# A change to a kernel

A Trainium2 kernel in Tile for eight cores. Each change is traced through the code before it is run; then its result is given, and at the end why.

## The inputs

From the reference program:

~~~python
D_MODEL = 1024
BATCH = 1
SEQ = 1024
DEPTH = 2
GRID_W = 64
NUM_MIXERS = 2
HEAD_DIM = 64
MIX_WIDTH = D_MODEL
A_HEADS = MIX_WIDTH // HEAD_DIM
A_WIN_ROWS = 8
A_WIN_COLS = 16
B_Q_HEADS = MIX_WIDTH // HEAD_DIM
B_KV_HEADS = 4
B_QBLK = 128
ROPE_THETA = 10000.0
ROPE_SECTION = HEAD_DIM // 2
PLE_DIM = 256
NORM_EPS = 1e-6
kernel_name = "hybrid_natten_gqa_axial_rope_encoder"
_drawn_inputs = setup_float32
def setup_float32(seed: int = 0) -> dict:
    key = jax.random.key(0)
    ks = jax.random.split(key, 16)
    n_a = (DEPTH + NUM_MIXERS - 1) // NUM_MIXERS
    n_b = DEPTH // NUM_MIXERS
    kv_w = B_KV_HEADS * HEAD_DIM
    b_in_w = 2 * MIX_WIDTH + 2 * kv_w
    nrm = lambda k, shape, fan: jax.random.normal(k, shape, jnp.float32) * (fan ** -0.5)
    gain = lambda k, shape: 1.0 + 0.05 * jax.random.normal(k, shape, jnp.float32)
    return {
        "x": jax.random.normal(ks[0], (BATCH, SEQ, D_MODEL), jnp.float32),
        "p": jax.random.normal(ks[1], (DEPTH, BATCH, SEQ, PLE_DIM), jnp.float32),
        "norm_g": gain(ks[2], (DEPTH, D_MODEL)),
        "a_w_in": nrm(ks[3], (n_a, D_MODEL, 4 * MIX_WIDTH), D_MODEL),
        "a_rpb": 0.1 * jax.random.normal(ks[4], (n_a, A_HEADS, 2 * A_WIN_ROWS - 1, 2 * A_WIN_COLS - 1), jnp.float32),
        "a_w_out": nrm(ks[5], (n_a, MIX_WIDTH, D_MODEL), MIX_WIDTH),
        "b_w_in": nrm(ks[6], (n_b, D_MODEL, b_in_w), D_MODEL),
        "b_q_norm": gain(ks[7], (n_b, HEAD_DIM)),
        "b_k_norm": gain(ks[8], (n_b, HEAD_DIM)),
        "b_w_out": nrm(ks[9], (n_b, MIX_WIDTH, D_MODEL), MIX_WIDTH),
        "ple_norm_g": gain(ks[10], (DEPTH, D_MODEL)),
        "ple_w_gate": nrm(ks[11], (DEPTH, D_MODEL, D_MODEL), D_MODEL),
        "ple_w_proj": nrm(ks[12], (DEPTH, PLE_DIM, D_MODEL), PLE_DIM),
        "final_norm_g": gain(ks[13], (D_MODEL,)),
    }
def setup_float32(seed=0):
    import zlib
    import numpy as np
    out = dict(_drawn_inputs(seed))
    spreads = {}
    factors = {'norm_g': 7.064, 'a_rpb': 8.0, 'b_q_norm': 8.0, 'b_k_norm': 8.0, 'ple_norm_g': 122.44}
    for name, (base, spread) in spreads.items():
        noise = np.random.default_rng([zlib.crc32(name.encode()), seed]).standard_normal(out[name].shape)
        drawn = base * np.exp(spread * noise) if base else spread * noise
        out[name] = __import__('jax').numpy.asarray(drawn.astype(out[name].dtype))
    for name, factor in factors.items():
        out[name] = (out[name] * factor).astype(out[name].dtype)
    return out
def setup_inputs():
    return {k: jnp.asarray(v).astype(jnp.bfloat16) for k, v in setup_float32(0).items()}
~~~

## The kernel

This version passes the check below. Parts that the changes do not touch are left out, as marked.

~~~python
import numpy as np
import ml_dtypes
from concourse import mybir, bass
from concourse.libnrt import logical_to_physical_core_id, get_dma_mask_from_physical, CoreAddress
F32 = mybir.dt.float32
F32R = mybir.dt.float32r
F16 = mybir.dt.float16
BF16 = mybir.dt.bfloat16
ALU = mybir.AluOpType
ACT = mybir.ActivationFunctionType
AX = mybir.AxisListType
EPS = 1e-6
G8 = [list(range(8))]
NEG = 30000.0
def input_shard_spec():
    return {}
def to_rank0(arm):
    me = logical_to_physical_core_id(arm.logical, arm.node_id_4)
    ph = logical_to_physical_core_id(arm.logical - arm.logical % 8, arm.node_id_4)
    ca = CoreAddress.from_physical(ph)
    return ca.pnc, ca.rid, get_dma_mask_from_physical(me, ph)
def host_tables():
# ... lines 23 to 36 left out
    flip = np.kron(np.eye(2), np.eye(64)[::-1])
    consts = np.concatenate([eye, flip, cm, (cm - 1.0) * NEG], 1).astype(ml_dtypes.bfloat16)
    return rope, consts
def kernel(tc, ins, outs):
    nc = tc.nc
    out = outs[0]
    x = ins["x"][0]
    rope_np, consts_np = host_tables()
    rope_d = nc.inline_tensor(rope_np)
    consts_d = nc.inline_tensor(consts_np)
    rpb_pad = nc.dram_tensor("rpb_pad", [1088], BF16)
    pid = nc.sync.partition_id()
    own = bass.ds(pid * 128, 128)
    def pool(name, **kw):
        c = tc.sbuf_pool(name=name, bufs=1, **kw)
        return c, c.__enter__()
    wpc, wp = pool("wts")
    def ppool(name):
        c = tc.psum_pool(name=name, bufs=1)
        return c, c.__enter__()
    def bank(pl, tag, bufs, dt=F32, nb=1):
        return pl.tile([128, nb * 2048 // (4 if dt in (F32, F32R) else 2)], dt, name="pt_" + tag, tag=tag, bufs=bufs)
    def half(n):
        return slice(n * 512, (n + 1) * 512)
    cst = wp.tile([128, 384], BF16, name="cst")
    nc.scalar.dma_start(out=cst[:], in_=consts_d[:, :])
    idb, flip, cm01, cmneg = cst[:, 0:128], cst[:, 128:256], cst[:, 256:320], cst[:, 320:384]
    idh = wp.tile([128, 128], F16, name="idh")
    mhalf = wp.tile([128, 16], F32, name="mhalf")
    nc.gpsimd.memset(mhalf[:], -0.5)
    kTa = wp.tile([128, 8, 4, 128], F16, name="kTa")
    qTa = wp.tile([128, 16, 128], F16, name="qTa")
    Mz = wp.tile([128, 16, 66], BF16, name="Mz")
    Vl = wp.tile([128, 4, 65], F16, name="Vl")
    one2 = float(np.array([1.0, 1.0], np.float16).view(np.float32)[0])
    f32v = lambda a: a.bitcast(F32)
    nc.gpsimd.memset(f32v(kTa[64:128].rearrange("p a b c -> p (a b c)")), 0.0)
    nc.gpsimd.memset(f32v(kTa[64:65].rearrange("p a b c -> p (a b c)")), one2)
    nc.gpsimd.memset(f32v(qTa[64:128].rearrange("p a b -> p (a b)")), 0.0)
    nc.gpsimd.memset(f32v(Mz[:].rearrange("p a b -> p (a b)")), 0.0)
    nc.gpsimd.memset(Vl[:, :, 64:65], 1.0)
    aqc, aq = pool("aq", side="right")
    qT = aq.tile([128, 2, 1024], F32R, name="qT")
    nc.gpsimd.memset(qT[64:128, 0].bitcast(F32), 0.0)
    nc.gpsimd.memset(qT[0:64, 1].bitcast(F32), 0.0)
    kT = aq.tile([128, 1024], F32R, name="kT")
    V = aq.tile([128, 8, 2, 65], F16, name="V")
    nc.gpsimd.memset(V[:, :, :, 64:65], 1.0)
    G = aq.tile([128, 8, 128], F32, name="G")
    Bt = aq.tile([128, 2, 24 * 64], BF16, name="Bt")
    ogT = aq.tile([128, 8, 128], F16, name="ogT")
    rstd = wp.tile([128, 8], F32, name="rstd")
    hrstd = wp.tile([128, 8], F32, name="hrstd")
    ogr = wp.tile([128, 8, 128], F16, name="ogr")
    pac, pa = pool("pa")
    p1c, p1 = ppool("psA")
    x_sb = pa.tile([128, 8, 1024], BF16, name="x_sb")
    wb = pa.tile([128, 8, 4, 128], BF16, name="wb")
    wr = pa.tile([128, 8, 4, 128], F32R, name="wr")
    hT = pa.tile([128, 8, 1024], F32R, name="hT")
    def ld_x(t, e):
        e.dma_start(out=x_sb[:, t, :], in_=x[t * 128:(t + 1) * 128, :])
    def ld_w(s):
        nc.sync.dma_start(out=wb[:, :, s, :], in_=ins["a_w_in"][0].rearrange("(k p) n -> p k n", p=128)[:, :, bass.ds(pid * 128 + s * 1024, 128)])
    gts = wp.tile([128, 4, 8], BF16, name="gts")
    def ld_g(i, g_):
        nc.scalar.dma_start(out=gts[:, i, :], in_=g_.rearrange("(k p) -> p k", p=128), allow_slow_non_contiguous=True)
    ld_x(0, nc.sync)
    ld_x(1, nc.sync)
    ld_x(2, nc.scalar)
    ld_x(3, nc.scalar)
    ld_g(0, ins["norm_g"][0])
    ld_w(0)
    ld_w(1)
    for t in range(4, 8):
        ld_x(t, nc.sync)
    ld_w(2)
    ld_w(3)
    gA = wp.tile([128, 8], F32, name="gA")
    nc.gpsimd.tensor_copy(gA[:], gts[:, 0, :])
    nc.gpsimd.tensor_copy(idh[:], idb)
    flat = ins["a_rpb"][0].rearrange("h a b -> h (a b)")
    nc.sync.dma_start(out=rpb_pad[64:64 + 930].rearrange("(h c) -> h c", h=2), in_=flat[bass.ds(pid * 2, 2), :])
    nc.sync.dma_start(out=rpb_pad[0:64], in_=flat[0, 0:64])
    nc.sync.dma_start(out=rpb_pad[994:1088], in_=flat[0, 0:94])
    xo = wp.tile([128, 1024], BF16, name="xo")
    nc.sync.dma_start(out=xo[:], in_=x[own, :])
    Ur = pa.tile([128, 2, 14, 64], BF16, name="Ur")
    for h in range(2):
        for qr in range(2):
            base = 64 + 465 * h + (-6 - qr + 7) * 31 + 15 - 63
            nc.sync.dma_start(out=Ur[qr * 64:qr * 64 + 64, h], in_=bass.AP(rpb_pad, base, [[1, 64], [31, 14], [1, 64]]))
    wout = wp.tile([128, 8, 1024], BF16, name="wout", tag="wo")
    wpj, po, wg = [], [], []
    def load_ple(i):
        wpj.append(wp.tile([128, 2, 1024], BF16, name="wpj%d" % i))
        po.append(wp.tile([128, 256], BF16, name="po%d" % i))
        nc.sync.dma_start(out=wpj[i][:], in_=ins["ple_w_proj"][i].rearrange("(k p) n -> p k n", p=128))
        nc.sync.dma_start(out=po[i][:], in_=ins["p"][i, 0][own, :])
    def load_wg(i, tag):
        wg.append(wp.tile([128, 8, 1024], BF16, name="wg%d" % i, tag=tag))
        nc.sync.dma_start(out=wg[i][:], in_=ins["ple_w_gate"][i].rearrange("(k p) n -> p k n", p=128))
    load_ple(0)
    nc.sync.dma_start(out=wout[:], in_=ins["a_w_out"][0].rearrange("(k p) n -> p k n", p=128))
    for i, g_ in enumerate([ins["ple_norm_g"][0], ins["norm_g"][1], ins["ple_norm_g"][1]]):
        nc.sync.dma_start(out=gts[:, i + 1, :], in_=g_.rearrange("(k p) -> p k", p=128), allow_slow_non_contiguous=True)
    load_wg(0, "wg")
    tab = wp.tile([128, 128], F32, name="tab")
    nc.sync.dma_start(out=tab[:], in_=rope_d[own, :])
    qkg = wp.tile([128, 2, 64], BF16, name="qkg")
    nc.sync.dma_start(out=qkg[:, 0], in_=ins["b_q_norm"][0].partition_broadcast(128))
    nc.sync.dma_start(out=qkg[:, 1], in_=ins["b_k_norm"][0].partition_broadcast(128))
    gfin = wp.tile([128, 1024], BF16, name="gfin")
    nc.sync.dma_start(out=gfin[:], in_=ins["final_norm_g"][:].partition_broadcast(128))
    msc = tc.manual_schedule(engines={mybir.EngineType.PE, mybir.EngineType.Activation, mybir.EngineType.DVE})
    msc.__enter__()
    ss = pa.tile([128, 8], F32, name="ss")
    def x_tile(t):
        for kh in range(2):
            pt = bank(p1, "tp", 2, BF16)
            for j in range(4):
                nc.tensor.transpose(pt[:, j * 128:(j + 1) * 128], x_sb[:, t, (kh * 4 + j) * 128:(kh * 4 + j + 1) * 128], idb)
            dst = hT[:, kh * 4:kh * 4 + 4, t * 128:(t + 1) * 128]
            src = pt[:, 0:512].rearrange("p (a b) -> p a b", b=128)
            if kh == 0:
                nc.vector.tensor_copy(dst, src)
            else:
                nc.scalar.copy(dst, src)
    def ssq_tile(t):
        junk = pa.tile([128, 1024], BF16, name="junk", tag="junk%d" % (t % 2), bufs=1)
        if t % 2 == 0:
            nc.scalar.activation(out=junk[:], in_=x_sb[:, t, :], func=ACT.Square, accum_out=ss[:, t:t + 1])
        else:
            nc.vector.tensor_tensor_reduce(out=junk[:], in0=x_sb[:, t, :], in1=x_sb[:, t, :], scale=1.0, scalar=0.0,
                                           op0=ALU.mult, op1=ALU.add, accum_out=ss[:, t:t + 1])
    def wscale(k, s0, e):
        if e == 0:
            nc.vector.tensor_scalar(wr[:, k, s0:s0 + 2, :], wb[:, k, s0:s0 + 2, :], gA[:, k:k + 1], None, op0=ALU.mult)
        elif e == 1:
            nc.scalar.activation(out=wr[:, k, s0:s0 + 2, :], in_=wb[:, k, s0:s0 + 2, :], func=ACT.Copy, scale=gA[:, k:k + 1])
        else:
            nc.gpsimd.tensor_scalar(wr[:, k, s0:s0 + 2, :], wb[:, k, s0:s0 + 2, :], gA[:, k:k + 1], None, op0=ALU.mult)
    Rbc = pa.tile([128, 1024], F32, name="Rbc")
    pqk = {}
    def proj_qk(s, n):
        pq = bank(p1, "pq", 4)
        for k in range(8):
            nc.tensor.matmul(pq[:], lhsT=wr[:, k, s, :], rhs=hT[:, k, half(n)], start=(k == 0), stop=(k == 7))
        pqk[s, n] = pq
    idr = wp.tile([128, 128], F32R, name="idr")
    nc.gpsimd.tensor_copy(idr[:], idb)
    rhl = wp.tile([128, 2, 8], F32R, name="rhl")
    def rbc(n):
        rb = bank(p1, "tp", 2)
        for t in range(4):
            for u in range(2):
                nc.tensor.matmul(rb[:, t * 128:(t + 1) * 128], lhsT=rhl[:, u, n * 4 + t:n * 4 + t + 1].broadcast_to([128, 128]), rhs=idr[:], start=(u == 0), stop=(u == 1))
        nc.scalar.copy(Rbc[:, half(n)], rb[:])
    def evac_qk(s, n):
        for h in range(2 - s):
            r = slice(64 * h, 64 * h + 64) if s == 0 else slice(0, 128)
            dst = qT[r, h, half(n)] if s == 0 else kT[:, half(n)]
            nc.vector.scalar_tensor_tensor(out=dst, in0=pqk[s, n][r], scalar=(0.125, 1.0)[s], in1=Rbc[r, half(n)], op0=ALU.mult, op1=ALU.mult)
    def bias_tile(h):
        ur = Ur[:, h].rearrange("p a b -> p (a b)")
        be = Bt[:, h, 0:896].rearrange("p (a b) -> p a b", b=64)
        for n in range(2):
            up = bank(p1, "tp", 2)
            nc.tensor.matmul(up[:, 0:448], lhsT=flip, rhs=ur[:, n * 448:(n + 1) * 448], start=True, stop=True)
            nc.vector.tensor_tensor(out=be[:, n * 7:n * 7 + 7], in0=up[:, 0:448].rearrange("p (a b) -> p a b", b=64),
                                    in1=cm01.unsqueeze(1).broadcast_to([128, 7, 64]), op=ALU.mult)
        nc.gpsimd.tensor_tensor(out=be, in0=be, in1=cmneg.unsqueeze(1).broadcast_to([128, 14, 64]), op=ALU.add)
        nc.gpsimd.tensor_copy(Bt[:, h, 896:1536], Bt[:, h, 128:768])
        nc.gpsimd.memset(Bt[0:64, h, 896 + 512:1536], -NEG)
        nc.gpsimd.memset(Bt[64:128, h, 896:896 + 64], -NEG)
        nc.gpsimd.memset(Bt[64:128, h, 1536 - 64:1536], -NEG)
    pvs = {}
    def vg_mm(t):
        pv = pvs[t] = bank(p1, "sm" if t % 4 < 2 else "tp", 2)
        for k in range(8):
            nc.tensor.matmul(pv[:, 0:256], lhsT=hT[:, k, t * 128:(t + 1) * 128], rhs=wr[:, k, 2:4, :].rearrange("p a b -> p (a b)"), start=(k == 0), stop=(k == 7))
    def vg_ev(t):
        pv = pvs[t]
        nc.vector.tensor_scalar(V[:, t, :, 0:64], pv[:, 0:128].rearrange("p (h d) -> p h d", d=64), rstd[:, t:t + 1], None, op0=ALU.mult)
        th = aq.tile([128, 128], F32, name="th", tag="th", bufs=8)
        gs = aq.tile([128, 128], F32, name="gs", tag="gs", bufs=8)
        nc.scalar.activation(out=th[:], in_=pv[:, 128:256], func=ACT.Tanh, scale=hrstd[:, t:t + 1])
        nc.scalar.activation(out=gs[:], in_=pv[:, 128:256], func=ACT.Copy, scale=hrstd[:, t:t + 1])
        nc.gpsimd.tensor_tensor(out=th[:], in0=th[:], in1=gs[:], op=ALU.mult)
        nc.gpsimd.tensor_tensor(out=G[:, t, :], in0=th[:], in1=gs[:], op=ALU.add)
    def ple_pre(i, al):
        tp = al(BF16)
        pT = wp.tile([128, 2, 128], BF16, name="pT%d" % i)
        for k in range(2):
            nc.tensor.transpose(tp[:, k * 128:(k + 1) * 128], po[i][:, k * 128:(k + 1) * 128], idb)
        nc.scalar.copy(pT[:].rearrange("p a b -> p (a b)"), tp[:, 0:256])
        hp = wp.tile([128, 1024], F32, name="hp%d" % i, tag="hp")
        for n in range(2):
            pp = al(F32)
            for k in range(2):
                nc.tensor.matmul(pp[:], lhsT=pT[:, k, :], rhs=wpj[i][:, k, half(n)], start=(k == 0), stop=(k == 1))
            nc.scalar.mul(hp[:, half(n)], pp[:], 0.5)
        return hp
    def warm(n):
        wm = bank(p1, "sm", 2)
        for _ in range(n):
            nc.tensor.matmul(wm[:, 0:384], lhsT=idb, rhs=cst[:], start=True, stop=True)
    warm(6)
    for t in range(4):
        x_tile(t)
        if t < 3:
            warm(2)
    for k in range(4):
        wscale(k, 0, 0)
        wscale(k + 4, 0, 1)
    ssq_tile(0)
    ssq_tile(1)
    proj_qk(0, 0)
    x_tile(4)
    x_tile(5)
    ssq_tile(2)
    ssq_tile(3)
    proj_qk(1, 0)
    x_tile(6)
    x_tile(7)
    for k in range(8):
        wscale(k, 2, 2 if k < 4 else (k % 2))
    for t in range(4, 8):
        ssq_tile(t)
    tmp = wp.tile([128, 8], F32, name="rtmp")
    nc.gpsimd.tensor_scalar(tmp[:], ss[:], 1.0 / 1024, EPS, op0=ALU.mult, op1=ALU.add)
    nc.gpsimd.tensor_tensor(out=rstd[:], in0=tmp[:], in1=mhalf[:, 0:8], op=ALU.pow)
    nc.gpsimd.tensor_scalar(hrstd[:], rstd[:], 0.5, None, op0=ALU.mult)
    proj_qk(0, 1)
    proj_qk(1, 1)
    bias_tile(0)
    vg_mm(0)
    bias_tile(1)
    vg_mm(1)
    nc.vector.tensor_copy(rhl[:, 0], rstd[:])
    nc.vector.tensor_tensor(out=rhl[:, 1], in0=rstd[:], in1=rhl[:, 0], op=ALU.subtract)
    rbc(0)
    rbc(1)
    vg_ev(0)
    vg_ev(1)
    hp0 = None
    for t in range(2, 8):
        vg_mm(t)
        vg_ev(t)
        if t < 6:
            evac_qk((t - 2) % 2, (t - 2) // 2)
        if t == 5:
            hp0 = ple_pre(0, lambda dt: bank(p1, "pq", 4, dt))
    p1c.__exit__(None, None, None)
    pac.__exit__(None, None, None)
    bwc, bw = pool("bw")
    win = bw.tile([128, 8, 2560], BF16, name="win")
    Va = bw.tile([128, 8, 4, 65], F16, name="Va")
    wsrc = ins["b_w_in"][0].rearrange("(k p) n -> p k n", p=128)
    load_ple(1)
    for c0, c1 in ((1024, 1536), (0, 1024), (1536, 2560)):
        nc.sync.dma_start(out=win[:, :, c0:c1], in_=wsrc[:, :, c0:c1])
    wbo = wp.tile([128, 8, 1024], BF16, name="wbo")
    nc.sync.dma_start(out=wbo[:], in_=ins["b_w_out"][0].rearrange("(k p) n -> p k n", p=128))
    load_wg(1, "wo")
    aac, aa = pool("aa", side="right")
    p2c_, pA = ppool("psB")
    def geom(b):
        if b < 2:
            return 0, 512
        if b >= 6:
            return 512, 512
        return (2 * b - 4) * 64, 640
    U = {}
    Sring = pA.tile([128, 2048], F32, name="Sring")
    Sring = pA.tile([128, 2048], F32, name="Sring")
    for b in range(8):
        U[b] = dict(rs=aa.tile([128, 2], F32, name="rs%d" % b), mx=aa.tile([128, 2], F32, name="mx%d" % b), PT={}, P={}, S={})
    def a_S(b, h):
        ks, nk = geom(b)
        base = ((2 * b + h) % 3) * 640
        cut = {0: 512, 640: 384, 1280: 256}[base]
        S = U[b]["S"][h] = Sring[:, base:base + 640]
        for o, n in ((0, cut), (cut, nk - cut)):
            if n:
                nc.tensor.matmul(S[:, o:o + n], lhsT=qT[:, h, b * 128:(b + 1) * 128], rhs=kT[:, ks + o:ks + o + n], start=True, stop=True)
    def a_soft(b, h):
        ks, nk = geom(b)
        u = U[b]
        if nk == 512:
            off = (ks // 64 - 2 * b + 6) * 64
            bias = Bt[:, h, off:off + 512]
        else:
            bias = Bt[:, h, 896:1536]
        Sn = aa.tile([128, 640], F32, name="Sn", tag="Sn", bufs=3)
        nc.vector.tensor_tensor_reduce(out=Sn[:, 0:nk], in0=u["S"][h][:, 0:nk], in1=bias, scale=-1.0, scalar=3.0e38,
                                       op0=ALU.add, op1=ALU.min, accum_out=u["mx"][:, h:h + 1])
        P = aa.tile([128, 640], F16, name="P", tag="P", bufs=4)
        nc.scalar.activation(out=P[:, 0:nk], in_=Sn[:, 0:nk], func=ACT.Exp, scale=-1.0, bias=u["mx"][:, h:h + 1])
        u["P"][h] = P
    def a_T(b, h):
        ks, nk = geom(b)
        u = U[b]
        ptp = bank(pA, "ptp", 3, F16)
        for c in range(nk // 128):
            nc.tensor.transpose(ptp[:, c * 128:(c + 1) * 128], u["P"][h][:, c * 128:(c + 1) * 128], idh[:])
        PT = aa.tile([128, 640], F16, name="PT", tag="PT", bufs=3)
        if h == 0:
            nc.vector.tensor_copy(PT[:, 0:nk], ptp[:, 0:nk])
        else:
            nc.scalar.copy(PT[:, 0:nk], ptp[:, 0:nk])
        u["PT"][h] = PT
    pob = bank(pA, "po", 1)
    potb = pob[:].bitcast(F16)
    def a_AV(b, h):
        ks, nk = geom(b)
        u = U[b]
        nch = nk // 128
        base = (b % 2) * 132
        for c in range(nch):
            nc.tensor.matmul(pob[:, base + h * 65:base + (h + 1) * 65], lhsT=u["PT"][h][:, c * 128:(c + 1) * 128], rhs=V[:, ks // 128 + c, h, :],
                             start=(c == 0), stop=(c == nch - 1))
    def a_rs(b):
        u = U[b]
        pv = u["pv"] = pob[:, (b % 2) * 132:(b % 2) * 132 + 130].rearrange("p (h d) -> p h d", d=65)
        nc.vector.reciprocal(u["rs"][:].unsqueeze(2), pv[:, :, 64:65])
        rG = u["rG"] = aa.tile([128, 2, 64], F32, name="rG", tag="rG", bufs=3)
        nc.gpsimd.tensor_tensor(out=rG[:], in0=G[:, b, :].rearrange("p (h d) -> p h d", d=64), in1=u["rs"][:].unsqueeze(2).broadcast_to([128, 2, 64]), op=ALU.mult)
    def a_og(b):
        u = U[b]
        og = u["og"] = aa.tile([128, 128], F16, name="og", tag="og", bufs=3)
        nc.vector.tensor_tensor(out=og[:].rearrange("p (h d) -> p h d", d=64), in0=u["pv"][:, :, 0:64], in1=u["rG"][:], op=ALU.mult)
    def a_ogT(b):
        og = U[b]["og"]
        tb = 544 + (b % 2) * 128
        nc.tensor.transpose(potb[:, tb:tb + 128], og[:], idh[:])
        nc.scalar.copy(ogT[:, b, :], potb[:, tb:tb + 128])
    a_S(0, 0)
    a_S(0, 1)
    for i in range(23):
        if i + 2 < 16:
            a_S((i + 2) // 2, i % 2)
        if i < 16:
            a_soft(i // 2, i % 2)
        if 0 <= i - 2 < 16:
            a_T((i - 2) // 2, i % 2)
        if 0 <= i - 3 < 16:
            a_AV((i - 3) // 2, (i - 3) % 2)
        if i >= 5 and i % 2 == 1 and (i - 5) // 2 < 8:
            a_rs((i - 5) // 2)
        if i >= 6 and i % 2 == 0 and (i - 6) // 2 < 8:
            a_og((i - 6) // 2)
        if i >= 7 and i % 2 == 1 and (i - 7) // 2 < 8:
            a_ogT((i - 7) // 2)
    with tc.collective(replica_groups=G8, shared_outs=[ogr[:]], sems=1) as cc:
        n = cc.remote_dma_broadcast_einops(ogr[:], ogT[:], remote_sem=cc.sems[0], rearrange="R p S f -> S p R f")
        cc.wait_inc(cc.sems[0], n, acquire=[ogr[:]])
    p2c_.__exit__(None, None, None)
    aac.__exit__(None, None, None)
    aqc.__exit__(None, None, None)
    p2c, p2 = pool("p2", side="right")
    p3c, p3 = ppool("psC")
    def pS():
        return bank(p3, "S", 2, nb=2)
    def pst(dt=F32):
        return bank(p3, "st", 3, dt)
    CG, SG = [], []
    for i, sc in ((0, 0.125), (1, 1.0)):
        cg = wp.tile([128, 64], F32, name="cg%d" % i)
        sg = wp.tile([128, 2, 2, 16], F32, name="sg%d" % i)
# ... lines 407 to 411 left out
        if sc != 1.0:
            nc.gpsimd.tensor_scalar(cg[:], cg[:], sc, None, op0=ALU.mult)
            nc.gpsimd.tensor_scalar(sg[:], sg[:], sc, None, op0=ALU.mult)
        CG.append(cg)
        SG.append(sg)
    xh0 = p2.tile([128, 1024], F32, name="xh0", tag="xh")
    nc.gpsimd.tensor_tensor(out=xh0[:], in0=xo[:], in1=hp0[:], op=ALU.add)
    def gain_T(src, gi, dst, k0, nk):
        tp = pst(F16)
        for j in range(nk):
            nc.tensor.transpose(tp[:, j * 128:(j + 1) * 128], src[:, (k0 + j) * 128:(k0 + j + 1) * 128], idh[:])
        nc.vector.tensor_tensor(out=dst[:, k0:k0 + nk, :], in0=tp[:, 0:nk * 128].rearrange("p (a b) -> p a b", b=128),
                                in1=gts[:, gi, k0:k0 + nk].unsqueeze(2).broadcast_to([128, nk, 128]), op=ALU.mult)
    def acc(py, lT, w, c0, ks):
        for k in ks:
            nc.tensor.matmul(py, lhsT=lT[:, k, :], rhs=w[:, k, c0:c0 + 512], start=(k == 0), stop=(k == 7))
    def sq_acc(src, s2, j, sl):
        jk = p2.tile([128, 512], BF16, name="jk", tag="jk", bufs=1)
        nc.scalar.activation(out=jk[:, 0:sl.stop - sl.start], in_=src[:, sl], func=ACT.Square, accum_out=s2[:, j:j + 1])
    def mean_eps(s2, nm, n):
        s1 = p2.tile([128, 4], F32, name=nm + "s1")
        a_ = s1[:, 0:1]
        nc.gpsimd.tensor_tensor(out=a_, in0=s2[:, 0:1], in1=s2[:, 1:2], op=ALU.add)
        for j in range(2, n):
            nc.gpsimd.tensor_tensor(out=a_, in0=a_, in1=s2[:, j:j + 1], op=ALU.add)
        nc.gpsimd.tensor_scalar(a_, a_, 1.0 / 1024, EPS, op0=ALU.mult, op1=ALU.add)
        return a_
    def rsq(src, nm, mulby=None):
        r = p2.tile([128, 1], F32, name=nm + "r")
        nc.gpsimd.tensor_tensor(out=r[:], in0=src, in1=mhalf[:, 0:1], op=ALU.pow)
        if mulby is not None:
            nc.gpsimd.tensor_scalar(r[:], r[:], mulby, None, op0=ALU.mult)
        return r
    PIECES = ((0, 512), (512, 256), (768, 256))
    def out_and_ple(i, lT, w, xres, hp, xh, nm, fin):
        x1h = p2.tile([128, 1024], F16, name="x1h", tag="xh16", bufs=2)
        xp = p2.tile([128, 1024], F32, name="xp", tag="xp")
        hTp = p2.tile([128, 8, 128], F16, name="hTp", tag="hT16", bufs=2)
        s2 = p2.tile([128, 2], F32, name=nm + "s2")
        py, pg = pS(), pS()
# ... lines 452 to 467 left out
        for j, (c0, cw) in enumerate(PIECES):
            sl = slice(c0, c0 + cw)
            t_ = p2.tile([128, 512], F32, name="t_ple", tag="t_ple", bufs=3)
# ... lines 471 to 473 left out
    x2h = p2.tile([128, 1024], F16, name="x2h", tag="xh16", bufs=2)
    x2 = p2.tile([128, 1024], F32, name="x2")
    hT2 = p2.tile([128, 8, 128], F16, name="hT2", tag="hT16", bufs=2)
    s2b = p2.tile([128, 4], F32, name="s2b")
    pkv = bank(p3, "o", 1)
    pq = [None]
    def fin0(j, sl, u, xp):
        nc.vector.tensor_tensor(out=x2h[:, sl], in0=u, in1=xp[:, sl], op=ALU.add)
        nc.gpsimd.tensor_tensor(out=x2[:, sl], in0=u, in1=xp[:, sl], op=ALU.add)
        sq_acc(x2h, s2b, j, sl)
        k0, nk = sl.start // 128, (sl.stop - sl.start) // 128
        gain_T(x2h, 2, hT2, k0, nk)
        acc(pkv[:], hT2, win, 1024, range(k0, k0 + nk))
        if j == 0:
            pq[0] = pS()
            acc(pq[0][:, half(0)], hT2, win, 0, range(4))
    out_and_ple(0, ogr, wout, xo, hp0, xh0, "pl0", fin0)
    pq = pq[0]
    acc(pq[:, half(0)], hT2, win, 0, range(4, 8))
    me2 = mean_eps(s2b, "b", 3)
    epsr = p2.tile([128, 1], F32, name="epsr")
    nc.gpsimd.tensor_scalar(epsr[:], me2, EPS, None, op0=ALU.mult)
    r2 = rsq(me2, "b")
    hr2 = p2.tile([128, 1], F32, name="hr2")
    nc.gpsimd.tensor_scalar(hr2[:], r2[:], 0.5, None, op0=ALU.mult)
    v3 = lambda a: a.rearrange("p (h d) -> p h d", d=64)
    def nr_stats(src, nh):
        w = nh * 64
        sq = p2.tile([128, 512], F32, name="sq", tag="sq", bufs=2)
        nc.scalar.activation(out=sq[:, 0:w], in_=src, func=ACT.Square)
        ssq = p2.tile([128, 8], F32, name="ssq", tag="ssq", bufs=2)
        nc.vector.reduce_sum(out=ssq[:, 0:nh], in_=v3(sq[:, 0:w]), axis=AX.X)
        rr = p2.tile([128, 8], F32, name="rr", tag="rr", bufs=3)
        tmp = p2.tile([128, 8], F32, name="rrt", tag="rrt", bufs=2)
        nc.gpsimd.tensor_scalar(tmp[:, 0:nh], ssq[:, 0:nh], 1.0 / 64, epsr[:], op0=ALU.mult, op1=ALU.add)
        nc.gpsimd.tensor_tensor(out=rr[:, 0:nh], in0=tmp[:, 0:nh], in1=mhalf[:, 0:nh], op=ALU.pow)
        return rr
    def rope(src, xs, eng, nh, i):
        w = nh * 64
        t1 = p2.tile([128, 512], F32, name="t1", tag="t1", bufs=2)
        t2 = p2.tile([128, 512], F32, name="t2", tag="t2", bufs=2)
        nc.vector.tensor_tensor(out=v3(t1[:, 0:w]), in0=v3(src), in1=CG[i][:].unsqueeze(1).broadcast_to([128, nh, 64]), op=ALU.mult)
        xv = xs.rearrange("p (h s u f) -> p h s u f", s=2, u=2, f=16)
        tv = t2[:, 0:w].rearrange("p (h s u f) -> p h s u f", s=2, u=2, f=16)
        for u in range(2):
            eng.tensor_tensor(out=tv[:, :, :, u], in0=xv[:, :, :, 1 - u], in1=SG[i][:, :, u].unsqueeze(1).broadcast_to([128, nh, 2, 16]), op=ALU.mult)
        nc.vector.tensor_tensor(out=t1[:, 0:w], in0=t1[:, 0:w], in1=t2[:, 0:w], op=ALU.add)
        return t1
    ql = p2.tile([128, 1024], F16, name="ql")
    GB = p2.tile([128, 1024], F32, name="GB")
    kTl = p2.tile([64, 4, 128], F16, name="kTl")
    kl = p2.tile([128, 256], F16, name="kl")
    def q_T(n):
        tq = pst(F16)
        for h in range(8):
            hh = n * 8 + h
            nc.tensor.transpose(tq[0:64, h * 128:(h + 1) * 128], ql[:, hh * 64:(hh + 1) * 64], idh[:])
        nc.vector.tensor_copy(qTa[0:64, n * 8:(n + 1) * 8].rearrange("p a b -> p (a b)"), tq[0:64, :])
    def scale_heads(dst, t1, rr, nh):
        nc.vector.tensor_tensor(out=v3(dst), in0=v3(t1), in1=rr[:, 0:nh].unsqueeze(2).broadcast_to([128, nh, 64]), op=ALU.mult)
    rrk = nr_stats(pkv[:, 0:256], 4)
# ... lines 535 to 544 left out
    with tc.collective(replica_groups=G8, shared_outs=[kTa[0:64], Va[:]], sems=2) as cc:
        n1 = cc.remote_dma_broadcast_einops(Va[:], Vl[:], remote_sem=cc.sems[0], repeat="R p h f -> S p R h f")
        n2 = cc.remote_dma_broadcast_einops(kTa[0:64], kTl[:], remote_sem=cc.sems[1], repeat="R p h f -> S p R h f")
        cc.wait_inc(cc.sems[0], n1, acquire=[Va[:]])
        cc.wait_inc(cc.sems[1], n2, acquire=[kTa[0:64]])
    t10 = rope(pq[:, half(0)], pq[:, half(0)], nc.vector, 8, 0)
# ... lines 551 to 555 left out
    xs = p2.tile([128, 512], F32, name="xs")
# ... lines 557 to 559 left out
    t_ = p2.tile([128, 1024], F32, name="tg", tag="xp")
    gs_ = p2.tile([128, 1024], F32, name="gs_", tag="xh")
# ... lines 562 to 567 left out
    ogb = p2.tile([128, 1024], F16, name="ogb", tag="xh16", bufs=2)
    def p1_head(h):
        kv = h // 4
        S = pS()
        for n in range(2):
            nc.tensor.matmul(S[:, half(n)], lhsT=qTa[:, h, :], rhs=kTa[:, 4 * n:4 * n + 4, kv, :], start=True, stop=True)
        nc.vector.reduce_max(out=Mz[:, h, 64:65], in_=S[:], axis=AX.X, negate=True)
    def p1_row(kv):
        mr = pst()
        for j in range(4):
            nc.tensor.matmul(mr[0:65, j * 128:(j + 1) * 128], lhsT=Mz[:, 4 * kv + j, 0:65], rhs=idb, start=True, stop=True)
        nc.scalar.copy(qTa[64:65, 4 * kv:4 * kv + 4, :].rearrange("p a b -> p (a b)"), mr[64:65, :])
    def st_exp(kv, c):
        st = pst()
        nc.tensor.matmul(st[:], lhsT=kTa[:, c, kv, :], rhs=qTa[:, 4 * kv:4 * kv + 4, :].rearrange("p a b -> p (a b)"), start=True, stop=True)
        pt = p2.tile([128, 512], F16, name="ptB", tag="ptB", bufs=4)
        nc.scalar.activation(out=pt[:], in_=st[:], func=ACT.Exp)
        return pt
    def av(kv, c, pt, o):
        for j in range(4):
            nc.tensor.matmul(o[:, j * 65:(j + 1) * 65], lhsT=pt[:, j * 128:(j + 1) * 128], rhs=Va[:, c, kv, :], start=(c == 0 and j == 0), stop=(c == 7), skip_group_check=True)
    def fin(kv, o):
        ov = o[:, 0:260].rearrange("p (h d) -> p h d", d=65)
        rc = p2.tile([128, 4], F32, name="rc", tag="rc", bufs=2)
        nc.vector.reciprocal(rc[:].unsqueeze(2), ov[:, :, 64:65])
        on = p2.tile([128, 256], F32, name="on", tag="on", bufs=2)
        nc.vector.tensor_tensor(out=v3(on[:]), in0=ov[:, :, 0:64], in1=rc[:].unsqueeze(2).broadcast_to([128, 4, 64]), op=ALU.mult)
        sl = slice(kv * 256, (kv + 1) * 256)
        e = nc.vector if kv == 3 else nc.gpsimd
        e.tensor_tensor(out=ogb[:, sl], in0=on[:], in1=GB[:, sl], op=ALU.mult)
    ogTb = p2.tile([128, 8, 128], F16, name="ogTb", tag="hT16", bufs=2)
    def ogb_T(kv):
        tp = pst(F16)
        for j in range(2):
            nc.tensor.transpose(tp[:, j * 128:(j + 1) * 128], ogb[:, (kv * 2 + j) * 128:(kv * 2 + j + 1) * 128], idh[:])
        nc.vector.tensor_copy(ogTb[:, kv * 2:kv * 2 + 2, :].rearrange("p a b -> p (a b)"), tp[:, 0:256])
# ... lines 604 to 608 left out
    for kv in range(4):
# ... lines 610 to 628 left out
        if kv == 2:
            hp1 = ple_pre(1, lambda dt: pst(dt))
            xh1 = p2.tile([128, 1024], F32, name="xh1", tag="xh")
            nc.gpsimd.tensor_tensor(out=xh1[:], in0=x2[:], in1=hp1[:], op=ALU.add)
    ogb_T(3)
    x4 = p2.tile([128, 1024], F32, name="x4", tag="x4")
    x4g = p2.tile([128, 1024], F32, name="x4g", tag="xs4g")
    s2f = p2.tile([128, 4], F32, name="s2f")
    def fin1(j, sl, u, xp):
        nc.vector.tensor_tensor(out=x4[:, sl], in0=u, in1=xp[:, sl], op=ALU.add)
        sq_acc(x4, s2f, j, sl)
        if j < 2:
            nc.gpsimd.tensor_tensor(out=x4g[:, sl], in0=x4[:, sl], in1=gfin[:, sl], op=ALU.mult)
        else:
            nc.vector.tensor_tensor(out=x4g[:, sl], in0=x4[:, sl], in1=gfin[:, sl], op=ALU.mult)
    out_and_ple(1, ogTb, wbo, x2, hp1, xh1, "pl1", fin1)
    rf = rsq(mean_eps(s2f, "fin", 3), "fin")
    yo = wp.tile([128, 2, 512], BF16, name="yo")
# ... lines 647 to 653 left out
    yall = fp.tile([128, 2, 8, 512], BF16, name="yall")
# ... lines 655 to 670 left out
~~~

## The check

Each version is built for the chip and then run in the instruction-level simulator with its race detector on. The run must end, and the outputs must be finite and agree with the reference within bounds. A version can fail by a data race, a semaphore race, a deadlock, NaN or inf, wrong values, a read of memory that it has not written, or a refusal by the build. The simulator fills memory that was never written with NaN and refuses most reads of bytes that still belong to an earlier tile. Tile gives a tile its slot at its first write; tiles of one tag take their slots in the order in which the code first writes them, while other ready work may be reordered; a deadlock over slots is found when the kernel is built.

## Change 1, to the kernel above

~~~diff
--- before.py
+++ after.py
@@ -83,11 +83,15 @@
     V = aq.tile([128, 8, 2, 65], F16, name="V")
     nc.gpsimd.memset(V[:, :, :, 64:65], 1.0)
     G = aq.tile([128, 8, 128], F32, name="G")
-    Bt = aq.tile([128, 2, 24 * 64], BF16, name="Bt")
+    Bt = aq.tile([128, 2, 23 * 64], BF16, name="Bt")
     ogT = aq.tile([128, 8, 128], F16, name="ogT")
     rstd = wp.tile([128, 8], F32, name="rstd")
     hrstd = wp.tile([128, 8], F32, name="hrstd")
     ogr = wp.tile([128, 8, 128], F16, name="ogr")
+    aac, aa = pool("aa", side="right")
+    Pz = [aa.tile([128, 640], F16, name="P%d" % i) for i in range(4)]
+    for p_ in Pz:
+        nc.gpsimd.memset(p_[:, 576:640], 0.0)
     pac, pa = pool("pa")
     p1c, p1 = ppool("psA")
     x_sb = pa.tile([128, 8, 1024], BF16, name="x_sb")
@@ -110,22 +114,22 @@
     ld_w(1)
     for t in range(4, 8):
         ld_x(t, nc.sync)
-    ld_w(2)
-    ld_w(3)
-    gA = wp.tile([128, 8], F32, name="gA")
-    nc.gpsimd.tensor_copy(gA[:], gts[:, 0, :])
-    nc.gpsimd.tensor_copy(idh[:], idb)
     flat = ins["a_rpb"][0].rearrange("h a b -> h (a b)")
     nc.sync.dma_start(out=rpb_pad[64:64 + 930].rearrange("(h c) -> h c", h=2), in_=flat[bass.ds(pid * 2, 2), :])
     nc.sync.dma_start(out=rpb_pad[0:64], in_=flat[0, 0:64])
     nc.sync.dma_start(out=rpb_pad[994:1088], in_=flat[0, 0:94])
-    xo = wp.tile([128, 1024], BF16, name="xo")
-    nc.sync.dma_start(out=xo[:], in_=x[own, :])
-    Ur = pa.tile([128, 2, 14, 64], BF16, name="Ur")
+    ld_w(2)
+    ld_w(3)
+    Ur = pa.tile([128, 2, 480], BF16, name="Ur")
     for h in range(2):
         for qr in range(2):
             base = 64 + 465 * h + (-6 - qr + 7) * 31 + 15 - 63
-            nc.sync.dma_start(out=Ur[qr * 64:qr * 64 + 64, h], in_=bass.AP(rpb_pad, base, [[1, 64], [31, 14], [1, 64]]))
+            nc.sync.dma_start(out=Ur[qr * 64:qr * 64 + 64, h, 0:468], in_=bass.AP(rpb_pad, base, [[1, 64], [1, 468]]))
+    xo = wp.tile([128, 1024], BF16, name="xo")
+    nc.sync.dma_start(out=xo[:], in_=x[own, :])
+    gA = wp.tile([128, 8], F32, name="gA")
+    nc.gpsimd.tensor_copy(gA[:], gts[:, 0, :])
+    nc.gpsimd.tensor_copy(idh[:], idb)
     wout = wp.tile([128, 8, 1024], BF16, name="wout", tag="wo")
     wpj, po, wg = [], [], []
     def load_ple(i):
@@ -151,9 +155,13 @@
     msc = tc.manual_schedule(engines={mybir.EngineType.PE, mybir.EngineType.Activation, mybir.EngineType.DVE})
     msc.__enter__()
     ss = pa.tile([128, 8], F32, name="ss")
+    turn = [0]
+    def b4(dt=F32):
+        turn[0] += 1
+        return bank(p1, ("tp", "po")[turn[0] % 2], 2, dt)
     def x_tile(t):
         for kh in range(2):
-            pt = bank(p1, "tp", 2, BF16)
+            pt = b4(BF16)
             for j in range(4):
                 nc.tensor.transpose(pt[:, j * 128:(j + 1) * 128], x_sb[:, t, (kh * 4 + j) * 128:(kh * 4 + j + 1) * 128], idb)
             dst = hT[:, kh * 4:kh * 4 + 4, t * 128:(t + 1) * 128]
@@ -179,15 +187,23 @@
     Rbc = pa.tile([128, 1024], F32, name="Rbc")
     pqk = {}
     def proj_qk(s, n):
-        pq = bank(p1, "pq", 4)
+        if s == 0:
+            pqk[n] = bank(p1, "S", 2, nb=2)
         for k in range(8):
-            nc.tensor.matmul(pq[:], lhsT=wr[:, k, s, :], rhs=hT[:, k, half(n)], start=(k == 0), stop=(k == 7))
-        pqk[s, n] = pq
+            nc.tensor.matmul(pqk[n][:, half(s)], lhsT=wr[:, k, s, :], rhs=hT[:, k, half(n)], start=(k == 0), stop=(k == 7))
     idr = wp.tile([128, 128], F32R, name="idr")
     nc.gpsimd.tensor_copy(idr[:], idb)
     rhl = wp.tile([128, 2, 8], F32R, name="rhl")
+    tmp = wp.tile([128, 8], F32, name="rtmp")
+    def rstd_half(n):
+        q = slice(4 * n, 4 * n + 4)
+        nc.gpsimd.tensor_scalar(tmp[:, q], ss[:, q], 1.0 / 1024, EPS, op0=ALU.mult, op1=ALU.add)
+        nc.gpsimd.tensor_tensor(out=rstd[:, q], in0=tmp[:, q], in1=mhalf[:, 0:4], op=ALU.pow)
+        nc.gpsimd.tensor_copy(rhl[:, 0, q], rstd[:, q])
+        nc.gpsimd.tensor_tensor(out=rhl[:, 1, q], in0=rstd[:, q], in1=rhl[:, 0, q], op=ALU.subtract)
+        nc.gpsimd.tensor_scalar(hrstd[:, q], rstd[:, q], 0.5, None, op0=ALU.mult)
     def rbc(n):
-        rb = bank(p1, "tp", 2)
+        rb = b4()
         for t in range(4):
             for u in range(2):
                 nc.tensor.matmul(rb[:, t * 128:(t + 1) * 128], lhsT=rhl[:, u, n * 4 + t:n * 4 + t + 1].broadcast_to([128, 128]), rhs=idr[:], start=(u == 0), stop=(u == 1))
@@ -196,30 +212,30 @@
         for h in range(2 - s):
             r = slice(64 * h, 64 * h + 64) if s == 0 else slice(0, 128)
             dst = qT[r, h, half(n)] if s == 0 else kT[:, half(n)]
-            nc.vector.scalar_tensor_tensor(out=dst, in0=pqk[s, n][r], scalar=(0.125, 1.0)[s], in1=Rbc[r, half(n)], op0=ALU.mult, op1=ALU.mult)
+            nc.vector.scalar_tensor_tensor(out=dst, in0=pqk[n][r, half(s)], scalar=(0.125, 1.0)[s], in1=Rbc[r, half(n)], op0=ALU.mult, op1=ALU.mult)
     def bias_tile(h):
-        ur = Ur[:, h].rearrange("p a b -> p (a b)")
         be = Bt[:, h, 0:896].rearrange("p (a b) -> p a b", b=64)
         for n in range(2):
-            up = bank(p1, "tp", 2)
-            nc.tensor.matmul(up[:, 0:448], lhsT=flip, rhs=ur[:, n * 448:(n + 1) * 448], start=True, stop=True)
+            up = b4()
+            u0 = Ur[:, h, n * 217:n * 217 + 64]
+            ur = bass.AP(u0.tensor, u0.offset, [u0.ap[0], [31, 7], [1, 64]])
+            nc.tensor.matmul(up[:, 0:448], lhsT=flip, rhs=ur, start=True, stop=True)
             nc.vector.tensor_tensor(out=be[:, n * 7:n * 7 + 7], in0=up[:, 0:448].rearrange("p (a b) -> p a b", b=64),
                                     in1=cm01.unsqueeze(1).broadcast_to([128, 7, 64]), op=ALU.mult)
         nc.gpsimd.tensor_tensor(out=be, in0=be, in1=cmneg.unsqueeze(1).broadcast_to([128, 14, 64]), op=ALU.add)
-        nc.gpsimd.tensor_copy(Bt[:, h, 896:1536], Bt[:, h, 128:768])
-        nc.gpsimd.memset(Bt[0:64, h, 896 + 512:1536], -NEG)
+        nc.gpsimd.tensor_copy(Bt[:, h, 896:1472], Bt[:, h, 128:704])
+        nc.gpsimd.memset(Bt[0:64, h, 896 + 512:1472], -NEG)
         nc.gpsimd.memset(Bt[64:128, h, 896:896 + 64], -NEG)
-        nc.gpsimd.memset(Bt[64:128, h, 1536 - 64:1536], -NEG)
     pvs = {}
     def vg_mm(t):
-        pv = pvs[t] = bank(p1, "sm" if t % 4 < 2 else "tp", 2)
+        pv = pvs[t] = b4()
         for k in range(8):
             nc.tensor.matmul(pv[:, 0:256], lhsT=hT[:, k, t * 128:(t + 1) * 128], rhs=wr[:, k, 2:4, :].rearrange("p a b -> p (a b)"), start=(k == 0), stop=(k == 7))
     def vg_ev(t):
         pv = pvs[t]
         nc.vector.tensor_scalar(V[:, t, :, 0:64], pv[:, 0:128].rearrange("p (h d) -> p h d", d=64), rstd[:, t:t + 1], None, op0=ALU.mult)
-        th = aq.tile([128, 128], F32, name="th", tag="th", bufs=8)
-        gs = aq.tile([128, 128], F32, name="gs", tag="gs", bufs=8)
+        th = aq.tile([128, 128], F32, name="th", tag="th", bufs=4)
+        gs = aq.tile([128, 128], F32, name="gs", tag="gs", bufs=4)
         nc.scalar.activation(out=th[:], in_=pv[:, 128:256], func=ACT.Tanh, scale=hrstd[:, t:t + 1])
         nc.scalar.activation(out=gs[:], in_=pv[:, 128:256], func=ACT.Copy, scale=hrstd[:, t:t + 1])
         nc.gpsimd.tensor_tensor(out=th[:], in0=th[:], in1=gs[:], op=ALU.mult)
@@ -237,87 +253,63 @@
                 nc.tensor.matmul(pp[:], lhsT=pT[:, k, :], rhs=wpj[i][:, k, half(n)], start=(k == 0), stop=(k == 1))
             nc.scalar.mul(hp[:, half(n)], pp[:], 0.5)
         return hp
-    def warm(n):
-        wm = bank(p1, "sm", 2)
+    wmt = [None]
+    def warm(n, al=None):
+        wm = (al or b4)()
         for _ in range(n):
             nc.tensor.matmul(wm[:, 0:384], lhsT=idb, rhs=cst[:], start=True, stop=True)
-    warm(6)
-    for t in range(4):
-        x_tile(t)
-        if t < 3:
-            warm(2)
-    for k in range(4):
-        wscale(k, 0, 0)
-        wscale(k + 4, 0, 1)
     ssq_tile(0)
     ssq_tile(1)
+    x_tile(0)
+    x_tile(1)
+    x_tile(2)
+    x_tile(3)
+    warm(2)
+    for k in range(8):
+        wscale(k, 0, (0, 1, 0, 2, 0, 1, 0, 2)[k])
+    ssq_tile(2)
+    ssq_tile(3)
+    rstd_half(0)
     proj_qk(0, 0)
     x_tile(4)
+    proj_qk(1, 0)
     x_tile(5)
-    ssq_tile(2)
-    ssq_tile(3)
-    proj_qk(1, 0)
+    ssq_tile(4)
+    ssq_tile(5)
     x_tile(6)
     x_tile(7)
+    ssq_tile(6)
+    ssq_tile(7)
+    rstd_half(1)
+    rbc(0)
     for k in range(8):
-        wscale(k, 2, 2 if k < 4 else (k % 2))
-    for t in range(4, 8):
-        ssq_tile(t)
-    tmp = wp.tile([128, 8], F32, name="rtmp")
-    nc.gpsimd.tensor_scalar(tmp[:], ss[:], 1.0 / 1024, EPS, op0=ALU.mult, op1=ALU.add)
-    nc.gpsimd.tensor_tensor(out=rstd[:], in0=tmp[:], in1=mhalf[:, 0:8], op=ALU.pow)
-    nc.gpsimd.tensor_scalar(hrstd[:], rstd[:], 0.5, None, op0=ALU.mult)
+        wscale(k, 2, (0, 2, 1, 2, 0, 2, 1, 2)[k])
+    evac_qk(0, 0)
+    evac_qk(1, 0)
     proj_qk(0, 1)
     proj_qk(1, 1)
     bias_tile(0)
+    bias_tile(1)
+    rbc(1)
     vg_mm(0)
-    bias_tile(1)
+    evac_qk(0, 1)
+    evac_qk(1, 1)
     vg_mm(1)
-    nc.vector.tensor_copy(rhl[:, 0], rstd[:])
-    nc.vector.tensor_tensor(out=rhl[:, 1], in0=rstd[:], in1=rhl[:, 0], op=ALU.subtract)
-    rbc(0)
-    rbc(1)
     vg_ev(0)
     vg_ev(1)
-    hp0 = None
-    for t in range(2, 8):
-        vg_mm(t)
-        vg_ev(t)
-        if t < 6:
-            evac_qk((t - 2) % 2, (t - 2) // 2)
-        if t == 5:
-            hp0 = ple_pre(0, lambda dt: bank(p1, "pq", 4, dt))
-    p1c.__exit__(None, None, None)
-    pac.__exit__(None, None, None)
-    bwc, bw = pool("bw")
-    win = bw.tile([128, 8, 2560], BF16, name="win")
-    Va = bw.tile([128, 8, 4, 65], F16, name="Va")
-    wsrc = ins["b_w_in"][0].rearrange("(k p) n -> p k n", p=128)
-    load_ple(1)
-    for c0, c1 in ((1024, 1536), (0, 1024), (1536, 2560)):
-        nc.sync.dma_start(out=win[:, :, c0:c1], in_=wsrc[:, :, c0:c1])
-    wbo = wp.tile([128, 8, 1024], BF16, name="wbo")
-    nc.sync.dma_start(out=wbo[:], in_=ins["b_w_out"][0].rearrange("(k p) n -> p k n", p=128))
-    load_wg(1, "wo")
-    aac, aa = pool("aa", side="right")
-    p2c_, pA = ppool("psB")
     def geom(b):
         if b < 2:
             return 0, 512
         if b >= 6:
             return 512, 512
-        return (2 * b - 4) * 64, 640
+        return (2 * b - 4) * 64, 576
     U = {}
-    Sring = pA.tile([128, 2048], F32, name="Sring")
-    Sring = pA.tile([128, 2048], F32, name="Sring")
     for b in range(8):
         U[b] = dict(rs=aa.tile([128, 2], F32, name="rs%d" % b), mx=aa.tile([128, 2], F32, name="mx%d" % b), PT={}, P={}, S={})
     def a_S(b, h):
         ks, nk = geom(b)
-        base = ((2 * b + h) % 3) * 640
-        cut = {0: 512, 640: 384, 1280: 256}[base]
-        S = U[b]["S"][h] = Sring[:, base:base + 640]
-        for o, n in ((0, cut), (cut, nk - cut)):
+        S = U[b]["S"][h] = bank(p1, "S", 2, nb=2)
+        for o, n in ((0, 512), (512, nk - 512)):
             if n:
                 nc.tensor.matmul(S[:, o:o + n], lhsT=qT[:, h, b * 128:(b + 1) * 128], rhs=kT[:, ks + o:ks + o + n], start=True, stop=True)
     def a_soft(b, h):
@@ -327,52 +319,63 @@
             off = (ks // 64 - 2 * b + 6) * 64
             bias = Bt[:, h, off:off + 512]
         else:
-            bias = Bt[:, h, 896:1536]
+            bias = Bt[:, h, 896:1472]
         Sn = aa.tile([128, 640], F32, name="Sn", tag="Sn", bufs=3)
         nc.vector.tensor_tensor_reduce(out=Sn[:, 0:nk], in0=u["S"][h][:, 0:nk], in1=bias, scale=-1.0, scalar=3.0e38,
                                        op0=ALU.add, op1=ALU.min, accum_out=u["mx"][:, h:h + 1])
-        P = aa.tile([128, 640], F16, name="P", tag="P", bufs=4)
+        P = Pz[(2 * b + h) % 4]
         nc.scalar.activation(out=P[:, 0:nk], in_=Sn[:, 0:nk], func=ACT.Exp, scale=-1.0, bias=u["mx"][:, h:h + 1])
         u["P"][h] = P
     def a_T(b, h):
         ks, nk = geom(b)
         u = U[b]
-        ptp = bank(pA, "ptp", 3, F16)
-        for c in range(nk // 128):
+        w = (nk + 127) // 128 * 128
+        ptp = bank(p1, "tp", 2, F16)
+        for c in range(w // 128):
             nc.tensor.transpose(ptp[:, c * 128:(c + 1) * 128], u["P"][h][:, c * 128:(c + 1) * 128], idh[:])
         PT = aa.tile([128, 640], F16, name="PT", tag="PT", bufs=3)
         if h == 0:
-            nc.vector.tensor_copy(PT[:, 0:nk], ptp[:, 0:nk])
+            nc.vector.tensor_copy(PT[:, 0:w], ptp[:, 0:w])
         else:
-            nc.scalar.copy(PT[:, 0:nk], ptp[:, 0:nk])
+            nc.scalar.copy(PT[:, 0:w], ptp[:, 0:w])
         u["PT"][h] = PT
-    pob = bank(pA, "po", 1)
-    potb = pob[:].bitcast(F16)
     def a_AV(b, h):
         ks, nk = geom(b)
         u = U[b]
-        nch = nk // 128
-        base = (b % 2) * 132
+        nch = (nk + 127) // 128
+        if h == 0:
+            u["po"] = bank(p1, "po", 2)
         for c in range(nch):
-            nc.tensor.matmul(pob[:, base + h * 65:base + (h + 1) * 65], lhsT=u["PT"][h][:, c * 128:(c + 1) * 128], rhs=V[:, ks // 128 + c, h, :],
+            nc.tensor.matmul(u["po"][:, h * 65:(h + 1) * 65], lhsT=u["PT"][h][:, c * 128:(c + 1) * 128], rhs=V[:, ks // 128 + c, h, :],
                              start=(c == 0), stop=(c == nch - 1))
     def a_rs(b):
         u = U[b]
-        pv = u["pv"] = pob[:, (b % 2) * 132:(b % 2) * 132 + 130].rearrange("p (h d) -> p h d", d=65)
+        pv = u["pv"] = u["po"][:, 0:130].rearrange("p (h d) -> p h d", d=65)
         nc.vector.reciprocal(u["rs"][:].unsqueeze(2), pv[:, :, 64:65])
-        rG = u["rG"] = aa.tile([128, 2, 64], F32, name="rG", tag="rG", bufs=3)
-        nc.gpsimd.tensor_tensor(out=rG[:], in0=G[:, b, :].rearrange("p (h d) -> p h d", d=64), in1=u["rs"][:].unsqueeze(2).broadcast_to([128, 2, 64]), op=ALU.mult)
+        if b < 6:
+            rG = u["rG"] = aa.tile([128, 2, 64], F32, name="rG", tag="rG", bufs=3)
+            nc.gpsimd.tensor_tensor(out=rG[:], in0=G[:, b, :].rearrange("p (h d) -> p h d", d=64), in1=u["rs"][:].unsqueeze(2).broadcast_to([128, 2, 64]), op=ALU.mult)
+        else:
+            a_og(b)
     def a_og(b):
         u = U[b]
+        if "og" in u:
+            return
         og = u["og"] = aa.tile([128, 128], F16, name="og", tag="og", bufs=3)
-        nc.vector.tensor_tensor(out=og[:].rearrange("p (h d) -> p h d", d=64), in0=u["pv"][:, :, 0:64], in1=u["rG"][:], op=ALU.mult)
+        if b < 6:
+            nc.vector.tensor_tensor(out=og[:].rearrange("p (h d) -> p h d", d=64), in0=u["pv"][:, :, 0:64], in1=u["rG"][:], op=ALU.mult)
+        else:
+            for h in range(2):
+                nc.vector.scalar_tensor_tensor(out=og[:, h * 64:h * 64 + 64], in0=u["pv"][:, h, 0:64], scalar=u["rs"][:, h:h + 1],
+                                               in1=G[:, b, h * 64:h * 64 + 64], op0=ALU.mult, op1=ALU.mult)
     def a_ogT(b):
-        og = U[b]["og"]
-        tb = 544 + (b % 2) * 128
-        nc.tensor.transpose(potb[:, tb:tb + 128], og[:], idh[:])
-        nc.scalar.copy(ogT[:, b, :], potb[:, tb:tb + 128])
+        u = U[b]
+        t_ = u["po"][:].bitcast(F16)[:, 544:672]
+        nc.tensor.transpose(t_, u["og"][:], idh[:])
+        nc.scalar.copy(ogT[:, b, :], t_)
     a_S(0, 0)
     a_S(0, 1)
+    hp0 = None
     for i in range(23):
         if i + 2 < 16:
             a_S((i + 2) // 2, i % 2)
@@ -388,10 +391,32 @@
             a_og((i - 6) // 2)
         if i >= 7 and i % 2 == 1 and (i - 7) // 2 < 8:
             a_ogT((i - 7) // 2)
+        if i < 3:
+            for t in (2 + 2 * i, 3 + 2 * i):
+                vg_mm(t)
+                vg_ev(t)
+        if i == 2:
+            pac.__exit__(None, None, None)
+            bwc, bw = pool("bw")
+            win = bw.tile([128, 8, 2560], BF16, name="win")
+            Va = bw.tile([128, 8, 4, 65], F16, name="Va")
+            wsrc = ins["b_w_in"][0].rearrange("(k p) n -> p k n", p=128)
+            load_ple(1)
+            for c0, c1 in ((1024, 1536), (0, 1024), (1536, 2560)):
+                nc.sync.dma_start(out=win[:, :, c0:c1], in_=wsrc[:, :, c0:c1])
+            wbo = bw.tile([128, 8, 1024], BF16, name="wbo")
+            nc.sync.dma_start(out=wbo[:], in_=ins["b_w_out"][0].rearrange("(k p) n -> p k n", p=128))
+            load_wg(1, "wo")
+        if i == 17:
+            hp0 = ple_pre(0, lambda dt: bank(p1, "S", 2, dt, nb=2)[:, 0:512 if dt == F32 else 1024])
+        if i >= 18:
+            wm = bank(p1, "S", 2, nb=2)
+            for _ in range(4):
+                nc.tensor.matmul(wm[:, 0:384], lhsT=idb, rhs=cst[:], start=True, stop=True)
     with tc.collective(replica_groups=G8, shared_outs=[ogr[:]], sems=1) as cc:
         n = cc.remote_dma_broadcast_einops(ogr[:], ogT[:], remote_sem=cc.sems[0], rearrange="R p S f -> S p R f")
         cc.wait_inc(cc.sems[0], n, acquire=[ogr[:]])
-    p2c_.__exit__(None, None, None)
+    p1c.__exit__(None, None, None)
     aac.__exit__(None, None, None)
     aqc.__exit__(None, None, None)
     p2c, p2 = pool("p2", side="right")
~~~

### Trace

1. The hunks, in order.
 - `Bt` shrinks to 23*64. Pool `aa` opens early on the right, with four fixed tiles `Pz`, zeroed at 576:640.
 - `ld_w(2)` and `ld_w(3)`, `xo` and `gA` move; `Ur` becomes [128,2,480], filled as 468 contiguous elements.
 - `b4` alternates PSUM tags "tp" and "po"; `proj_qk` puts both s halves in one two-bank "S" tile; `rstd_half` works on four columns.
 - `bias_tile` reads overlapping rows of `Ur`; `th` and `gs` go to 4 buffers.
 - The prologue is reordered; `vg_mm` for t = 2..7 moves into the attention loop; `psA` and `psB` become one PSUM pool.
 - `geom` gives 576; `a_S`, `a_T`, `a_AV`, `a_rs`, `a_og` and `a_ogT` use tags "S", "tp" and "po".
 - At i=2 `pa` closes and `bw` opens, now holding `wbo`; `ple_pre` runs at i=17 and filler matmuls from i=18.

2. Does `Ur` cover its reads? For n=1 the last element is 217 + 6*31 + 63 = 466, below 468. In DRAM the smallest base is 64+0+15-63 = 16 (h=0, qr=1). The largest is 64+465+31+15-63 = 512, whose last element is 512+63+467 = 1042, below 1088. The three DMAs to `rpb_pad` fill 0:64, 64:994 and 994:1088. The old row step 31 matches `[31, 7]`, and 217 is 7*31. The partition step stays `u0.ap[0]`, which meets the one-row rule for dim 0. Closed.

3. Is the nine-row bias right? The copy takes 128:704 to 896:1472, which is 576 elements. Partitions 0:64 have row 8 masked and 64:128 row 0. The dropped tenth row was masked for both halves before. For b=5, ks=384 and 384+576 = 960, within `kT`. Closed.

4. What does the fifth transposed chunk read? `a_T` has w=640 for nk=576. Columns 576:640 of each `Pz` tile come from `nc.gpsimd.memset(p_[:, 576:640], 0.0)`, and the Exp writes only `P[:, 0:nk]`, at most 576. `PT` is copied for 0:640, so the surplus keys carry weight zero. `V` index ks//128+4 is 4 at b=2 and 7 at b=5. `V` is written for t=0,1 before the loop and for t=2..7 at i=0..2, while the first `a_AV` comes at i=3. Zero times a finite value is zero. Closed.

5. SBUF, now that `aa` and `pa` coexist.
 - Old overlap: `wp` about 90272 B including `wbo`, `aq` 34848, `pa` 85536, total 210656 B.
 - New: `wp` 73888, `aq` 30496 (`Bt` 5888, `th` and `gs` 2048 each), `pa` 83872, `aa` 19456 (`Pz` 5120, `Sn` 7680, `PT` 3840, `rG` 1536, `og` 768, `rs` and `mx` 512 with padding).
 - The sum is 207712 B against about 208 KiB, and below the old overlap. `bw` with `wbo` is about 60.5 KB, less than the `pa` it replaces. No refusal follows.

6. PSUM space: "tp" 2 banks, "po" 2, "S" 2*2, so 8 banks exactly. Each matmul output stays in one bank: `proj_qk` uses `half(s)`, and `a_S` splits at 512.

7. Does closing `pa` at i=2 strand a reader? `hT` and `wr` are last read by `vg_mm(7)`, in the same trip and before the exit. `Rbc` and `Ur` are finished earlier, and `rtmp` is in `wp`. `ple_pre(0)` reads `po`, `wpj` and `idb`, all in `wp`. Nothing is stranded.

8. Engine legality. `rstd_half` runs on GpSimd with SBUF operands only. The new `scalar_tensor_tensor` in `a_og` has one PSUM tensor input and an SBUF `G`, on VectorE, and all start at partition 0. That respects the one-PSUM-input limit in the Trainium skill's PSUM page.

9. Can the "S" slots turn? `pqk[0]` and `pqk[1]` are evacuated before `a_S(0,0)`. At i=0 `a_S(1,0)` wants the slot of S(0,0), whose reader `a_soft(0,0)` is written afterwards, but that reader is on VectorE and its inputs are already complete. PE simply waits for VectorE. The `ple_pre` tiles at i=17 come after the last `a_S` at i=13. Closed.

10. Can the "po" slots turn? `bank(p1, "po", 2)` is taken once per b, at h=0. By `a_AV((i - 3) // 2, (i - 3) % 2)`, the first writes fall at i=3 for b=0, i=5 for b=1 and i=7 for b=2. The earlier b4 users are all evacuated by i=2.
 The accessors of po(0) are AV at i=3 and 4, `a_rs(0)` at i=5, `a_og(0)` at i=6, then `a_ogT(0)` at i=7. `a_ogT` touches the same tile: `t_ = u["po"][:].bitcast(F16)[:, 544:672]`, a PE transpose into it and a ScalarE copy out.

11. Which comes first in trip i=7? The loop body calls `a_S(4,1)`, `a_soft(3,1)`, `a_T(2,1)`, `a_AV(2,0)`, then `a_rs(1)`, and `a_ogT(0)` last. So PE reaches the first write of po(2) before the transpose into po(0). Both slots are then held: po(0) awaits `a_ogT(0)`, and po(1) awaits `a_ogT(1)` at i=9. PE needs a slot that only its own later instruction can free.

12. Could a reorder break the cycle? Tile may reorder ready work, and the transpose depends only on `og(0)`, from i=6. However, the code enters `tc.manual_schedule` with PE, Activation and DVE, and no exit from it is printed before this loop. Its name and the hand-pipelined order indicate that PE keeps the written order. Step 9's harmless case crossed engines; this one is PE against PE.
 The former code had no such wait: `pob` was one tile for the whole loop, with halves chosen by `b % 2`, and no slot was released between blocks.

13. Accumulation bits in po: the transpose clears the bank's bits, but both AV groups of that b have stopped by i=2b+4. Bytes 1088:1344 are disjoint from the 520 bytes of the sums. No wrong value arises there.

14. Left-out lines (`out_and_ple`, `host_tables`, and where `bw` closes) leave the lifetime of `wbo` partly unseen. No finding rests on it.

15. Weighing: bias, zero padding, space and operands close. The remaining fault is the "po" ring: two slots, with the third tile's first PE write placed ahead of the PE transpose that finishes the first tile. With PE order held to the code, this is a certain slot cycle found at build; only freedom to move the transpose ahead would let it through. The forecast is a deadlock.

Verdict before the run: it deadlocks (chance of passing: 22 in 100).

### Result

The version deadlocked.

~~~text
concourse.bass_interp.DeadlockException: Deadlock detected!
Tile wg1_611 (needed by I-612, InstDMACopy from kernel.py::142) is waiting for a slot of tag 'wo' of pool 'wts' (bufs=1); all of that tag's slots are held by wout_178.
Tile pt_po_703 (needed by I-704, InstMatmult from kernel.py::349) is waiting for a slot of tag 'po' of pool 'psA' (bufs=2); all of that tag's slots are held by pt_po_626, pt_po_661.
If the tiles on a line above must be live at the same time, raise bufs= for their tag or give some of them another tag.
Core 0, ins I-705, InstMatmult from kernel.py::349 deadlocked waiting for instruction I-704, InstMatmult from kernel.py::349 to start in instruction I-705
Core 0, ins I-706, InstMatmult from kernel.py::349 deadlocked waiting for instruction I-705, InstMatmult from kernel.py::349 to start in instruction I-706
Core 0, ins I-712, InstMatmult from kernel.py::374 deadlocked waiting for instruction I-708, InstMatmult from kernel.py::349 to start in instruction I-712
Core 0, ins I-713, InstTensorCopy from kernel.py::375 deadlocked waiting for instruction I-712, InstMatmult from kernel.py::374 to complete in instruction I-713
Core 0, ins I-715, InstMatmult from kernel.py::314 deadlocked waiting for instruction I-712, InstMatmult from kernel.py::374 to start in instruction I-715
Core 0, ins I-716, InstMatmult from kernel.py::314 deadlocked waiting for instruction I-715, InstMatmult from kernel.py::314 to start in instruction I-716
Core 0, ins I-719, InstActivation from kernel.py::327 deadlocked waiting for instruction I-713, InstTensorCopy from kernel.py::375 to start in instruction I-719
Core 0, ins I-721, InstMatmult from kernel.py::335 deadlocked waiting for instruction I-716, InstMatmult from concourse/kernel
~~~

## Trying a fix

Steps 10 and 11 found this: `pt_po_703` is po(2), with `pt_po_626` and `pt_po_661` as po(0) and po(1). I-712 (line 374) is the trapped transpose. PE order must put `a_ogT(b)` before `a_AV(b + 2, 0)`; with eight banks taken, a third buffer cannot fit.

~~~diff
--- before.py
+++ after.py
@@ -384,4 +384,6 @@
         if 0 <= i - 2 < 16:
             a_T((i - 2) // 2, i % 2)
+        if i >= 7 and i % 2 == 1 and (i - 7) // 2 < 8:
+            a_ogT((i - 7) // 2)
         if 0 <= i - 3 < 16:
             a_AV((i - 3) // 2, (i - 3) % 2)
@@ -390,6 +392,4 @@
         if i >= 6 and i % 2 == 0 and (i - 6) // 2 < 8:
             a_og((i - 6) // 2)
-        if i >= 7 and i % 2 == 1 and (i - 7) // 2 < 8:
-            a_ogT((i - 7) // 2)
         if i < 3:
             for t in (2 + 2 * i, 3 + 2 * i):
~~~

In trip 7 PE now transposes `og(0)`, ready since trip 6, and ScalarE empties it before `a_AV(2, 0)` takes the slot; trips 9 to 17 repeat this. Sums, tiles and bank counts stay the same. The `wg1` line only waits for `wout`, whose readers come later, as before. The remaining risk is a fault behind the deadlock, such as the lifetime of `wbo` in `bw`, whose close is left out. A pass is the likelier end. Chance of passing: 80 in 100.

The patched version passed the check.

The run confirms that moving `a_ogT` ahead of `a_AV` lets the build finish and the values agree; the patched version was not run on a chip. The patch cures the fault for the check and undoes no line of the change. It gives up issuing `a_AV` before the transpose in the odd trips 7 to 17, an order that could not run anyway. A place before `a_T` would also serve by the code, though no run tested it. The order that the try calls a must is needed only while `a_ogT` writes into the `po` tile; the message also names another tag as a remedy, and that was not tried.

## Why change 1 failed

The deciding rule comes from the message and the stated check: a tile waits for a slot until all users of an earlier tile are done. The instruction that frees a slot therefore must not stand behind the one that needs it on an engine that keeps its written order. The original kernel also called `a_AV` before `a_ogT`, but a single `pob` served all blocks, so there was no slot to wait for.

On a chip. The build stops while the instructions are being ordered, so no program exists and nothing reaches a chip.

The trace in hindsight. The forecast was right, and steps 10 and 11 decided it. Step 5 is false in its "about 60.5 KB" for `bw` with `wbo`, which is 40960 + 4160 + 16384 = 61504 B; it remains below the 83872 B of `pa`, so its conclusion holds. Step 12 only inferred, from the name `tc.manual_schedule` and the hand-pipelined order, that PE keeps the written order; the failing run's I-712 waiting for I-708 to start settles that. The patched version bears out the conclusions of steps 2 to 9 and 13 within the check, since it keeps all those lines.

To carry over. When one long-lived tile is replaced by a small ring of tiles and an engine keeps its written order, list each tile's last user on every engine. Check that the first write of the tile that reuses its slot is not placed, on its own engine, ahead of such a user or of any instruction that such a user waits for. Here the ScalarE copy out of po(0) waits for the PE transpose, and that transpose stood behind the first write of po(2).
